# A change to a kernel

A Trainium2 kernel in raw Bass. Each change is traced through the code before it is run; then its result is given, and at the end why.

## The inputs

From the reference program:

~~~python
D_MODEL = 2048
BATCH = 1
SEQ = 256
DEPTH = 1
N_MEM = 256
NORM_EPS = 1e-6
SSD_WIDTH = D_MODEL // 2
SSD_HEAD_DIM = 64
SSD_HEADS = SSD_WIDTH // SSD_HEAD_DIM
SSD_GROUPS = 2
SSD_HEADS_PER_GROUP = SSD_HEADS // SSD_GROUPS
SSD_STATE = 128
SSD_CONV = 4
SSD_CHUNK = 128
SSD_CONV_DIM = SSD_WIDTH + 2 * SSD_GROUPS * SSD_STATE
SSD_IN = SSD_WIDTH + SSD_CONV_DIM + SSD_HEADS
RWKV_WIDTH = D_MODEL - SSD_WIDTH
RWKV_HEAD_DIM = 64
RWKV_HEADS = RWKV_WIDTH // RWKV_HEAD_DIM
RWKV_DECAY_RANK = 96
RWKV_AAA_RANK = 96
RWKV_GATE_RANK = 256
RWKV_IN = 3 * RWKV_WIDTH + RWKV_DECAY_RANK + RWKV_AAA_RANK + RWKV_GATE_RANK
RWKV_LN_EPS = 64e-5
MIX_WIDTH = SSD_WIDTH + RWKV_WIDTH
D_IN = SSD_IN + RWKV_IN
XATTN_HEADS = 4
XATTN_HEAD_DIM = D_MODEL // XATTN_HEADS
D_FF = 4 * D_MODEL
N_Q_HEADS = 16
N_KV_HEADS = 2
HEAD_DIM = 64
Q_PER_KV = N_Q_HEADS // N_KV_HEADS
WINDOW = 128
BLOCK = 128
ATTN_WIDTH = N_Q_HEADS * HEAD_DIM
KV_WIDTH = N_KV_HEADS * HEAD_DIM
SSM_GROUP = 16
def setup_inputs(seed=0):
    out = dict(first_inputs(seed))
    for name, value in second_inputs(seed + 1).items():
        if name != "x":
            out[name + "_2"] = value
    return out
def setup_inputs(seed=0):
    import zlib
    import numpy as np
    out = dict(_drawn_inputs(seed))
    spreads = {}
    factors = {'ssd_conv_b': 5.883,
     'ssd_norm_g': 4.377,
     'rwkv_w2': 6.392,
     'rwkv_a0': 3.647,
     'rwkv_k_k': 4.021,
     'rwkv_k_a': 2.707,
     'rwkv_ln_w': 7.649,
     'rwkv_ln_b': 8.0,
     'norm_x_g': 8.0,
     'norm_mem_g': 8.0,
     'norm_ffn_g': 2.973,
     'attn_norm_g_2': 6.805,
     'b_in_2': 4.392,
     'attn_sinks_2': 17.051,
     'ssm_a_re_2': 64.0,
     'ssm_a_im_2': 30.192,
     'ssm_log_dt_2': 37.48,
     'ssm_b_re_2': 41.376,
     'ssm_b_im_2': 46.216,
     'ssm_c_re_2': 42.456,
     'ssm_c_im_2': 42.584,
     'b_glu_2': 8.0,
     'ffn_norm_g_2': 3.642,
     'conv_b_2': 5.382,
     'final_norm_g_2': 7.755}
    for name, (base, spread) in spreads.items():
        noise = np.random.default_rng([zlib.crc32(name.encode()), seed]).standard_normal(out[name].shape)
        drawn = base * np.exp(spread * noise) if base else spread * noise
        out[name] = __import__('jax').numpy.asarray(drawn.astype(out[name].dtype))
    for name, factor in factors.items():
        out[name] = (out[name] * factor).astype(out[name].dtype)
    return out
~~~

## The kernel

This version passes the check below. Parts that the changes do not touch are left out, as marked.

~~~python
from contextlib import ExitStack
from dataclasses import dataclass
import numpy as np
import concourse.bass as bass
from concourse import mybir
F32 = mybir.dt.float32
F32R = mybir.dt.float32r
I32 = mybir.dt.int32
ACT = mybir.ActivationFunctionType
ALU = mybir.AluOpType
AX = mybir.AxisListType
P = 128
T = 256
D = 2048
KT = D // P
EPS = 1e-6
UNIT = 256
# ... lines 18 to 22 left out
CK = 4
RING = 4
RW = 1024 // P
# ... lines 26 to 31 left out
U_TILES = C0 + 2
# ... lines 33 to 35 left out
Q = 128
NCH = T // Q
LEVELS = 7
# ... lines 39 to 47 left out
QT = ST // 4
# ... lines 49 to 51 left out
CONST_COLS = {}
# ... lines 53 to 57 left out
def constants():
    i, j = np.arange(P)[:, None], np.arange(P)[None, :]
    lev = [((i >> (k + 1)) == (j >> (k + 1))) & (((j >> k) & 1) == 1) & (((i >> k) & 1) == 0)
# ... lines 61 to 70 left out
        self.at, self.n = {}, 0
    def add(self, name, cols):
        self.at[name] = (self.n, cols)
        self.n += cols
PARAMS = Params()
# ... lines 76 to 132 left out
def at_least(eng, s, value):
    if not (isinstance(value, int) and value < 1):
        eng.wait_ge(s, value)
# ... lines 136 to 139 left out
class Stream:
# ... lines 141 to 144 left out
        def sem(name):
            return stack.enter_context(nc.semaphore(name))
        self.x = sb("x", [P, KT, T])
        at = BASE + KT * T * 4
# ... lines 149 to 161 left out
        self.work = stack.enter_context(nc.psum_tensor("work", [P, 4, 512], F32))
# ... lines 163 to 183 left out
    def const(self, name, n=P):
        return self.consts[:, CONST_COLS[name]:CONST_COLS[name] + n]
    def par(self, name, i=None, n=1):
        at, cols = PARAMS.at[name]
# ... lines 188 to 194 left out
    def ring(self, stack, tag, parts=True, raw=None):
# ... lines 196 to 198 left out
        place = sb("raw", [P, RING, CK * UNIT])
# ... lines 200 to 239 left out
    def sp(self, eng, ph, skip=0):
# ... lines 241 to 255 left out
    def act(self, eng, phs, aside=None, emit=None, at=None, last=None, finish=True, beside=None):
        at = at or phs[-1]
# ... lines 258 to 286 left out
    def act_split(self, eng, ph, v, j, emit=None, squares=None):
# ... lines 288 to 294 left out
    def act_chunk(self, eng, ph, v, j, k):
# ... lines 296 to 300 left out
        eng.activation(self.hi[:, slot, :], self.raw[:, slot, :], ACT.Copy).then_inc(self.s_hi, 1)
# ... lines 302 to 317 left out
    def act_finish(self, eng, ph, v, s):
# ... lines 319 to 339 left out
        if kind in SPLITS:
            eng.activation(pair(ph.out, v, ph.t0)[:, :, 0, :], self.th[:, s], ACT.Copy).then_inc(done, 1)
# ... lines 342 to 352 left out
    def dve(self, eng, phs, aside=None, at=None, emit=None, last=None, finish=True, beside=None):
        at = at or phs[-1]
# ... lines 355 to 380 left out
    def split_low(self, eng, ph, v, j, k):
# ... lines 382 to 384 left out
        eng.tensor_tensor(self.lo[:, slot, :], self.raw[:, slot, :],
                          self.hi[:, slot, :].bitcast(F32), ALU.subtract).then_inc(self.s_lo, 1)
    def evacuate(self, eng, ph, v, s):
# ... lines 388 to 445 left out
        rs = self.rstd[:].unsqueeze(1).to_broadcast([P, 2, T])
        if kind == "scaled":
            eng.tensor_tensor(pair(ph.out, v, ph.t0), got, rs, ALU.mult).then_inc(self.s_free, 1)
            return
        eng.tensor_tensor(cur, got, rs, ALU.mult).then_inc(self.s_free, 1)
# ... lines 451 to 500 left out
    def pool_finish(self, eng, ph, v, s):
# ... lines 502 to 517 left out
        eng.tensor_tensor(out[:, :, 1, :], self.th[:, s], out[:, :, 0, :].bitcast(F32),
                          ALU.subtract).then_inc(self.s_pool, 1)
    def pe(self, eng, phs, beside=None):
# ... lines 521 to 528 left out
    def unit(self, eng, ph, v, j, beside=None):
# ... lines 530 to 534 left out
        for k in range(ph.nc):
# ... lines 536 to 547 left out
            for t in range(2):
                out = self.acc[:, s, t * T:(t + 1) * T]
                for q in range(CK):
# ... lines 551 to 553 left out
                    if ph.kind == "tok":
                        cols = slice(q * UNIT, (q + 1) * UNIT)
# ... lines 556 to 559 left out
                    else:
                        cols = slice(q * UNIT + t * P, q * UNIT + (t + 1) * P)
# ... lines 562 to 593 left out
    def sem(name):
        taken.append(nc.alloc_semaphore(name=name))
        return taken[-1]
# ... lines 597 to 599 left out
        self.eng, self.s, self.n = eng, s, 0
# ... lines 601 to 604 left out
def over(ap, n):
    return ap.unsqueeze(1).to_broadcast([ap.shape[0], n, ap.shape[1]])
def spread(ap, n):
    return ap.unsqueeze(2).to_broadcast([ap.shape[0], ap.shape[1], n])
def rwkv_prepare(nc, dram, s, u, b, low, lw):
    with ExitStack() as st:
        sem = semaphores(nc, st)
# ... lines 612 to 619 left out
        f1, kk, bb, kr, vt, bt, kt, sfac, xpk, zpk = (b[n] for n in (
# ... lines 621 to 623 left out
        sa, tanh = scr[:, 0:2048], scr[:, 2048:2048 + T]
# ... lines 625 to 633 left out
        cs, ex, kraw, ksq = sem("sums_ready"), sem("exps_ready"), sem("kk_raw"), sem("kk_squared")
# ... lines 635 to 641 left out
        rows = lambda hh: slice(64 * hh, 64 * hh + 64)
        def blocks(eng, c, hh, store):
            bank = (s.work, s.acc)[c][:, 2 * hh:2 * hh + 2, :].rearrange("p b n -> p (b n)")
            bank = bank.rearrange("p (g t n) -> p g t n", t=2, n=P)
            packed = dpk[:].rearrange("p (q g h t) -> p h g t q", g=8, h=2, t=2)[:, hh, 4 * c:4 * c + 4]
# ... lines 647 to 649 left out
        with nc.Block() as block:
            @block.tensor
            def _(eng):
# ... lines 653 to 697 left out
                for i, src in enumerate((bb, u[:, K0:K0 + RW, :])):
                    for j in range(RW):
                        ins = eng.transpose(s.work[:, 2 * i + j // 4, (j % 4) * P:(j % 4 + 1) * P],
                                            src[:, j, 0:Q], s.const("ident"))
                ins.then_inc(tts, 1)
            @block.scalar
            def _(eng):
# ... lines 705 to 711 left out
                eng.activation(sa, kkf, ACT.Square).then_inc(ksq, 1)
# ... lines 713 to 719 left out
                eng.wait_ge(cs, 1)
# ... lines 721 to 726 left out
                eng.activation(vts, s.work[:].rearrange("p a b -> p (a b)"), ACT.Copy).then_inc(vcp, 1)
                for c in range(NCH):
                    eng.wait_ge(scd, c + 1)
                    blocks(eng, c, 1, lambda o, i: eng.activation(o, i, ACT.Copy, scale=-1.0)).then_inc(eva, 1)
                eng.wait_ge(tts, 1)
                eng.activation(bt[:], s.work[:, 0:2, :].rearrange("p a b -> p (a b)"), ACT.Copy)
                eng.activation(kt[:], s.work[:, 2:4, :].rearrange("p a b -> p (a b)"), ACT.Copy)
            @block.vector
            def _(eng):
# ... lines 736 to 741 left out
                for i in range(2 * RW):
                    if i % 4 == 0:
                        eng.wait_ge(sg, i // 4 + 1)
                    ins = eng.tensor_tensor_scan(f1[:, i, 1:Q + 1], s.const("ones"),
                                                 decays[:, i // 2, (i % 2) * Q:(i % 2 + 1) * Q], 0.0, ALU.mult, ALU.add)
                link(ins)
                f4 = f1[:].rearrange("p (j c) q -> p j c q", c=2)
                eng.tensor_tensor(karg[:], f4[:, :, 0, Q], f4[:, :, 0, Q // 2], ALU.subtract)
                link(eng.tensor_copy(mid[:], f1[:, :, Q // 2]))
                eng.tensor_tensor(f1[:], f1[:], spread(mid[:], Q + 1), ALU.subtract)
                eng.tensor_tensor(karg[:], karg[:], mid[:].rearrange("p (j c) -> p j c", c=2)[:, :, 1],
                                  ALU.add).then_inc(cs, 1)
# ... lines 754 to 776 left out
                eng.tensor_tensor(chunks(bbf), chunks(bbf), f2[:, :, 1:Q + 1], ALU.mult)
                for c in range(NCH):
                    ins = eng.tensor_tensor(kr[:, :, c, 0, :], kk[:, :, c * Q:(c + 1) * Q], f4[:, :, c, 0:Q], ALU.mult)
# ... lines 780 to 784 left out
                eng.tensor_tensor(chunks(k), chunks(k), f2[:, :, 1:Q + 1], ALU.mult).then_inc(kht, 1)
                for c in range(NCH):
                    eng.wait_ge(scd, c + 1)
                    blocks(eng, c, 0, lambda o, i: eng.tensor_scalar(o, i, -1.0, None, ALU.mult)).then_inc(evd, 1)
                for c in range(NCH):
                    eng.tensor_tensor(kr[:, :, c, 1, :], u[:, R0:R0 + RW, c * Q:(c + 1) * Q], f4[:, :, c, 1:Q + 1],
# ... lines 791 to 794 left out
                    ins = eng.transpose(tpk[:, 496 * h:496 * h + 512], dpk[:, 512 * h:512 * h + 512])
                    link(ins)
                low_part = tpk[:].rearrange("p (k i j) -> p k i j", k=2, j=32)
                x4 = xs[:].rearrange("p (k i) c -> p k i c", k=2)
                for i in range(1, 16):
                    link(eng.tensor_tensor(tmp[:, :, 0:i, 0:i],
                                           low_part[:, :, i, 0:i].unsqueeze(2).to_broadcast([P, 2, i, i]),
                                           x4[:, :, 0:i, 0:i].rearrange("p k j c -> p k c j"), ALU.mult))
                    link(eng.tensor_reduce(x4[:, :, i, 0:i], tmp[:, :, 0:i, 0:i], AX.X, ALU.add))
                turned = dpk[:].rearrange("p (w c n) -> p w c n", w=2, n=32)
                eng.tensor_copy(turned[:, 0], xs[:].rearrange("p n c -> p c n"))
                for h in range(2):
                    ins = eng.tensor_copy(turned[:, 1, :, 16 * h:16 * h + 16], x4[:, h])
                link(ins)
                eng.transpose(xpk[:], dpk[:, 0:512])
                eng.transpose(zpk[:], dpk[:, 512:1024])
def rwkv_chunks(nc, dram, s, u, b, low, lw):
    FIRST = 4
    NL = LEVELS - FIRST
    with ExitStack() as st:
# ... lines 815 to 843 stand in the diff
                eng.dma_start(low[:], dram["g2"]).then_inc(lw, 16)
            @block.gpsimd
            def _(eng):
                for m in range(4):
# ... lines 848 to 855 stand in the diff
                            n = NL * 2 * m + 2 * (q - FIRST) + gi
# ... lines 857 to 869 stand in the diff
                for m in range(4):
                    xm = xms[m % 2]
                    mask = over(s.consts[:, CONST_COLS["upper"]:CONST_COLS["upper"] + 2 * Q], 4)
                    for n, dst, scored, masked in ((0, ab, sa, ma), (2, cr, sc, mc)):
                        for gi in range(2):
                            it = 2 * m + gi
                            eng.wait_ge(scored, it + 1)
                            at_least(eng, yr, it - 1)
                            eng.tensor_tensor(dst[:, gi].rearrange("p h a q -> p h (a q)"),
                                              banks[gi][:, n:n + 2, :].rearrange("p a (h q) -> p (a h) q", h=2),
                                              mask, ALU.mult).then_inc(masked, 1)
# ... lines 881 to 901 stand in the diff
                        for gi in range(2):
                            it = 2 * m + gi
                            eng.wait_ge(sr, it + 1)
                            for t in range(2):
                                j = 2 * (it % 4) + t
                                for hh in range(2):
                                    ins = eng.tensor_scalar(sp[rows(hh), j, hh, :],
                                                            banks[gi][rows(hh), 2, 64 * t:64 * t + 64],
                                                            sfac[rows(hh), j:j + 1], None, ALU.mult)
                            ins.then_inc(sw, 1)
            @block.scalar
            def _(eng):
                for m in range(4):
                    for q in range(FIRST, LEVELS):
# ... lines 916 to 924 stand in the diff
                                eng.activation(rh[:, gi], banks[gi][:, 0, 0:256], ACT.Copy,
                                               scale=-1.0).then_inc(rc, 1)
                    for gi in range(2):
# ... lines 928 to 934 stand in the diff
                        eng.wait_ge(yr, it + 1)
                        eng.activation(u[:, R0 + 2 * g:R0 + 2 * g + 2, c * Q:(c + 1) * Q],
                                       banks[gi][:, 1, 0:256].rearrange("p (a q) -> p a q", a=2),
                                       ACT.Copy).then_inc(yc, 1)
            @block.tensor
            def _(eng):
                def scores(m, n, src, scored):
                    toks = slice(m // 2 * Q, (m // 2 + 1) * Q)
                    for gi in range(2):
                        it = 2 * m + gi
                        bk = banks[gi]
                        if n == 0:
                            at_least(eng, yc, it - 1)
                        else:
                            at_least(eng, sw, min(it - 1, 4) + 1 if it > 1 else 0)
                        for j, hh, h in heads(it):
                            ins = eng.matmul(bk[:, n + hh, (h % 2) * 2 * Q:(h % 2 + 1) * 2 * Q], src[rows(hh), j, toks],
                                             kr[rows(hh), j, m // 2].rearrange("p a q -> p (a q)"), start=True, stop=True)
                        ins.then_inc(scored, 1)
                def products(m, gi, q):
                    it, bk, xm = 2 * m + gi, banks[gi], xms[m % 2]
                    if q < LEVELS - 1:
                        eng.wait_ge(ltr, (NL - 1) * 2 * m + 2 * (q - FIRST) + gi + 1)
                    if q == FIRST:
                        eng.wait_ge(xi, it + 1)
# ... lines 960 to 971 stand in the diff
                    it, n, bk = 2 * m + gi, NL * 2 * m + 2 * (q - FIRST) + gi, banks[gi]
                    eng.wait_ge(pc, n + 1)
                    if q == FIRST:
                        eng.wait_ge(zi, it + 1)
# ... lines 976 to 991 stand in the diff
                    for j, hh, h in sorted(heads(it)):
                        out = banks[gi][:, 0, column(h):column(h) + 64]
                        if c == 1 and hh == 0:
                            if h == 0:
                                eng.wait_ge(sw, it - 2)
                            eng.matmul(banks[gi][:, 0, column(h):column(h) + 128], kr[:, j, c, 0, :],
                                       sp[:, j].rearrange("p h n -> p (h n)"), start=True, stop=False)
                        hd = 2 * j + hh
                        ins = eng.matmul(out, cr[:, gi, h, 0, :], vt[:, c, 64 * hd:64 * hd + 64],
                                         start=c == 0, stop=c == 0 or hh == 1)
                    ins.then_inc(rr, 1)
                for m in range(4):
                    c = m // 2
                    scores(m, 0, bb, sa)
                    scores(m, 2, u[:, K0:K0 + RW, :], sc)
                    for q in range(FIRST, LEVELS - 1):
                        for gi in range(2):
                            products(m, gi, q)
                        for gi in range(2):
                            joins(m, gi, q)
                    last = LEVELS - 1
                    products(m, 0, last)
                    right_sides(m, 0)
                    products(m, 1, last)
                    joins(m, 0, last)
                    right_sides(m, 1)
                    joins(m, 1, last)
# ... lines 1019 to 1028 stand in the diff
                        eng.wait_ge(uc, it + 1)
                        for j, hh, h in heads(it):
                            hd = 2 * j + hh
                            out = banks[gi][64 * hh:64 * hh + 64, 1, (h % 2) * Q:(h % 2 + 1) * Q]
                            if c == 1:
                                eng.matmul(out, sp[:, j, hh, :], kr[:, j, c, 1, :], start=True, stop=False)
                            eng.matmul(out, us[:, gi, column(h):column(h) + 64], ab[:, gi, h, 1, :], start=c == 0, stop=False)
                            ins = eng.matmul(out, vt[:, c, 64 * hd:64 * hd + 64], cr[:, gi, h, 1, :],
                                             start=False, stop=True)
                        ins.then_inc(yr, 1)
                        if c == 0:
                            for j, hh, h in heads(it):
                                hd = 2 * j + hh
                                out = banks[gi][64 * hh:64 * hh + 64, 2, 64 * (h % 2):64 * (h % 2) + 64]
                                cols = slice(64 * hd, 64 * hd + 64)
                                eng.matmul(out, bt[:, cols], us[:, gi, column(h):column(h) + 64], start=True, stop=False)
                                ins = eng.matmul(out, kt[:, cols], vt[:, 0, cols], start=False, stop=True)
                            ins.then_inc(sr, 1)
def rwkv_output(nc, s, u, b, low, lw, wr):
    with ExitStack() as st:
        sem = semaphores(nc, st)
        g2 = low
        room = alloc(nc, st, "next_room", [P, (NEXT_RING - U_TILES * T - 2 * 1024 - 16 * (Q + 1) - 2 * RW * T)])
# ... lines 1052 to 1055 left out
        flat = lambda t: t.rearrange("p a t -> p (a t)")
        y, bonus = u[:, R0:R0 + RW, :], u[:, V0:V0 + RW, :]
        bones = s.const("half_ones")
# ... lines 1059 to 1063 left out
        cols = lambda q: slice(512 * q, 512 * q + 512)
        mixed = lambda q, part: s.a0[:, RW + 2 * q:RW + 2 * q + 2, part, :]
        with nc.Block() as block:
# ... lines 1067 to 1070 left out
            def _(eng):
# ... lines 1072 to 1078 left out
                for q in range(4):
                    eng.matmul(s.acc[:, q, :], bones, flat(y)[:, cols(q)], start=True, stop=True).then_inc(ms, 1)
                for j in range(RW):
# ... lines 1082 to 1084 left out
                    ins = eng.matmul(s.acc[0:16, 0, 0:T], s.const("sel")[:, 16 * j:16 * j + 16], kk[:, j, :],
# ... lines 1086 to 1090 left out
                for i in range(RW):
                    ins = eng.matmul(slot(s.acc, i), s.const("back", RW * P)[0:16, i * P:(i + 1) * P], inv[:],
# ... lines 1093 to 1102 left out
            def _(eng):
                eng.activation(s.eps[:, 4:5], s.eps[:, 1:2], ACT.Sqrt)
                for q in range(4):
                    eng.wait_ge(md, q + 1)
                    eng.activation(flat(kk[:])[:, cols(q)], flat(yv[:])[:, cols(q)], ACT.Square).then_inc(sq, 1)
# ... lines 1108 to 1110 left out
                for q in range(4):
                    eng.wait_ge(fin, q + 1)
                    eng.activation(mixed(q, 0), yv[:, 2 * q:2 * q + 2, :], ACT.Copy).then_inc(hi, 1)
            @block.vector
            def _(eng):
                link = Link(eng, lk)
                def low_part(q):
                    eng.wait_ge(hi, q + 1)
                    eng.tensor_tensor(mixed(q, 1), yv[:, 2 * q:2 * q + 2, :], mixed(q, 0).bitcast(F32), ALU.subtract)
                for q in range(4):
                    eng.wait_ge(ms, q + 1)
                    eng.scalar_tensor_tensor(out=flat(yv[:])[:, cols(q)], in0=s.acc[:, q, :], scalar=-1.0 / 64,
                                             in1=flat(y)[:, cols(q)], op0=ALU.mult, op1=ALU.add).then_inc(md, 1)
# ... lines 1124 to 1127 left out
                for q in range(4):
                    eng.wait_ge(vb, q + 1)
                    link(eng.tensor_tensor(flat(yv[:])[:, cols(q)], flat(yv[:])[:, cols(q)], s.acc[:, q, :], ALU.mult))
# ... lines 1131 to 1135 left out
                    eng.tensor_tensor(flat(yv[:])[:, cols(q)], flat(yv[:])[:, cols(q)], s.work[:, q, :],
# ... lines 1137 to 1141 left out
def rwkv(nc, dram, s, u, low, lw):
    wr = s.phase("w_out_r", "w_out_r", 8, 2, 2, s.a0[:, 8:16], "acc")
    with ExitStack() as st:
        b = {n: alloc(nc, st, n, shape) for n, shape in (
            ("f1", [P, 2 * RW, Q + 1]), ("kk", [P, RW, T]), ("bb", [P, RW, T]))}
# ... lines 1147 to 1154 left out
class ChunkedScan:
    LEAD = 4
    def __init__(self, nc, st, s, u, sem, wr):
# ... lines 1158 to 1173 left out
        (dtr, lk, axr, exr, ear, dar, decs, decr, xtr, xdr, bcr, bck, str_, stc, dmr, sgr, ecr, elr, mmr, cxr,
         yr, yd, sqr, smr, inr, outr, hir, pk) = (sem(n) for n in (
# ... lines 1176 to 1181 left out
        flat = lambda t: t.rearrange("p a t -> p (a t)")
        def ssd_y(eng, it):
# ... lines 1184 to 1194 left out
            ins.then_inc(yr, 1)
# ... lines 1196 to 1200 left out
        def segment(eng, it):
# ... lines 1202 to 1214 left out
            eng.matmul(segments[gi], s.const("lower"), rhs, start=True, stop=True).then_inc(sgr, 1)
        def tensor(eng, n):
# ... lines 1217 to 1229 left out
            elif n == 2:
                eng.wait_ge(dar, 1)
                eng.matmul(s.work[:, 3, 0:NH], s.const("lower"), da[:, 0, :], start=True, stop=True).then_inc(decs, 1)
# ... lines 1233 to 1253 left out
        def scalar(eng):
# ... lines 1255 to 1260 left out
            eng.activation(flat(btok[:]), s.work[:, 2, 0:2 * P], ACT.Copy).then_inc(bck, 1)
# ... lines 1262 to 1267 left out
            eng.activation(stt[:], s.work[:, 2:4, :].rearrange("p a b -> p (a b)"), ACT.Copy).then_inc(stc, 1)
# ... lines 1269 to 1287 left out
            for g in range(2):
                eng.wait_ge(outr, 3 + g)
                eng.activation(s.a0[:, 4 * g:4 * g + 4, 0, :], ys[:, 4 * g:4 * g + 4, :], ACT.Copy).then_inc(hir, 1)
# ... lines 1291 to 1297 left out
        def vector(eng):
# ... lines 1299 to 1341 left out
            def mask(it):
# ... lines 1343 to 1352 left out
            for it in range(8):
# ... lines 1354 to 1356 left out
                eng.tensor_tensor(mm[:, gi], el[:, gi], over(cbm[:, q // 2, c, :], 4), ALU.mult).then_inc(mmr, 1)
# ... lines 1358 to 1360 left out
                eng.wait_ge(yr, it + 1)
# ... lines 1362 to 1383 left out
            for g in range(2):
# ... lines 1385 to 1387 left out
                eng.tensor_tensor(s.a0[:, h, 1, :], ys[:, h, :], s.a0[:, h, 0, :].bitcast(F32),
                                  ALU.subtract).then_inc(self.low, 1)
        self.tensor, self.scalar, self.pool, self.vector = tensor, scalar, pool, vector
class MemoryNorm:
    def __init__(self, dram, s, vx, kx, scan, sem):
        self.dram, self.s, self.scan = dram, s, scan
        self.flat = vx[:].rearrange("p a n -> p (a n)")
# ... lines 1395 to 1400 left out
    def sp(self, eng, q):
# ... lines 1402 to 1404 left out
        eng.dma_start(self.flat[:, q * n:(q + 1) * n], self.dram["mem"][:, q * n:(q + 1) * n]).then_inc(self.loaded[q], 16)
# ... lines 1406 to 1449 left out
def cross_attention(nc, s, qx, kx, vx, pe_, pt, stats, a1, sem, fo):
# ... lines 1451 to 1455 left out
    bank = lambda i: (s.work if i < 4 else s.acc)[:, i % 4, :]
    raw = qx[:].rearrange("p (r a) t -> p r (a t)", r=RING)
    with nc.Block() as block:
# ... lines 1459 to 1491 left out
        def _(eng):
# ... lines 1493 to 1496 left out
            for h in range(XH):
                eng.wait_ge(trd, h + 1)
                eng.activation(pt[:, h].rearrange("p m q -> p (m q)"), bank(h), ACT.Copy).then_inc(cpd, 1)
            for n in range(8):
                eng.wait_ge(pvd, n + 1)
                eng.activation(a1[:, 2 * n:2 * n + 2, 0, :], bank(4 + n % 4).rearrange("p (a t) -> p a t", a=2),
                               ACT.Copy).then_inc(hid, 1)
        @block.vector
        def _(eng):
# ... lines 1506 to 1514 left out
            for n in range(8):
                eng.wait_ge(hid, n + 1)
                eng.tensor_tensor(a1[:, 2 * n:2 * n + 2, 1, :], bank(4 + n % 4).rearrange("p (a t) -> p a t", a=2),
                                  a1[:, 2 * n:2 * n + 2, 0, :].bitcast(F32), ALU.subtract).then_inc(lod, 1)
# ... lines 1519 to 1536 left out
def attentions(nc, dram, s, u, wr, raw):
    with ExitStack() as st:
        sem = semaphores(nc, st)
        with ExitStack() as early:
            place = alloc(nc, early, "u_place", [P, U_TILES, T])
            scan = ChunkedScan(nc, early, s, u, sem, wr)
        a1 = alloc(nc, st, "a1", [P, KT, 2, T], F32R)
        with ExitStack() as qkv:
            qx, kx = (alloc(nc, qkv, n, [P, KT, T]) for n in ("qx", "kx"))
# ... lines 1546 to 1586 left out
            with ExitStack() as xs:
# ... lines 1588 to 1591 left out
                cross_attention(nc, s, qx, kx, vx, pe_, pt, stats, a1, semaphores(nc, xs), fo)
    return a1, fo, qx[:].rearrange("p (r a) t -> p r (a t)", r=RING)
def final_norm(nc, s, g, out_dram=None):
    with ExitStack() as st, nc.Block() as block:
        sem = semaphores(nc, st)
        sm, rt, rs, nm = (sem(g + n) for n in ("_sum", "_root", "_rstd", "_normed"))
# ... lines 1598 to 1607 left out
        def _(eng):
            eng.wait_ge(rt, 1)
            eng.reciprocal(s.rstd[:], s.root[:]).then_inc(rs, 1)
            eng.wait_ge(rs, 1)
# ... lines 1612 to 1614 left out
        if out_dram is not None:
            @block.sync
            def _(eng):
                for q in range(4):
                    eng.wait_ge(nm, 4 * q + 4)
                    eng.dma_start(out_dram[:, 1024 * q:1024 * q + 1024],
                                  s.x[:, 4 * q:4 * q + 4, :].rearrange("p a t -> p (a t)")).then_inc(rs, 16)
                eng.wait_ge(rs, 65)
# ... lines 1623 to 1638 left out
        eng.scalar_tensor_tensor(out=s.x[:, kt, :], in0=s.x[:, kt, :], scalar=s.par(g, kt), in1=self.first,
                                 op0=ALU.mult, op1=ALU.mult)
class StateTables:
    def __init__(self, nc, dram, s, stack, states, sem):
        self.dram, self.s, self.states = dram, s, states
        self.cr, self.ci, self.gr, self.gi, self.tmp = (alloc(nc, stack, "t_" + n, [P, ST, 16]) for n in (
            "cr", "ci", "gr", "gi", "tmp"))
# ... lines 1646 to 1667 left out
    def act_waves(self, eng):
# ... lines 1669 to 1671 left out
        eng.activation(self.co[:], self.rc[:], ACT.Sin).then_inc(self.waves, 1)
# ... lines 1673 to 1700 left out
    def pool_factors(self, eng):
        link, em, sqs, s = self.link, self.em, self.sqs, self.s
        tt, ts = eng.tensor_tensor, eng.tensor_scalar
        abr, abi, zr, zi, t1, den = self.abr, self.abi, self.zr, self.zi, self.t1, self.den
# ... lines 1705 to 1731 left out
    def pool_tables(self, eng, half):
# ... lines 1733 to 1735 left out
        for i in range(2):
            q = 2 * half + i
            mine = slice(QT * q, QT * q + QT)
# ... lines 1739 to 1754 left out
            for k, src in enumerate((self.gr, self.gi)):
                for b in range(QT):
                    for g in range(2):
                        rows, at = slice(64 * g, 64 * g + 64), 32 * b + 16 * g
# ... lines 1759 to 1763 left out
class WindowAttention:
    BANKS = 4
    def __init__(self, s, ua, ah, pa, tab, keys, probs, small, slp, sem):
        self.s, self.ua, self.ah, self.pa = s, ua, ah, pa
        flat = tab[:].rearrange("p a b -> p (a b)")
        self.sc = [flat[:, 2048 * g:2048 * g + 2048] for g in range(3)]
# ... lines 1770 to 1869 left out
    def act(self, eng, c):
        if c == 0:
            eng.wait_ge(self.vturned, 1)
            eng.activation(self.vtk.rearrange("p m d -> p (m d)"), self.s.acc[:, 3, 0:2 * P],
                           ACT.Copy).then_inc(self.vcopied, 1)
# ... lines 1875 to 1913 left out
    def copy_probs(self, eng, g, b):
# ... lines 1915 to 1918 left out
        eng.activation(self.pt[:, g % 2, 512 * b:512 * b + 512], src, ACT.Copy).then_inc(self.copied, 1)
    def output_high(self, eng, i):
        eng.wait_ge(self.summed, i + 1)
        eng.activation(self.of_output(i, 0), self.out_bank(i).rearrange("p (a q) -> p a q", a=4),
                       ACT.Copy).then_inc(self.high, 1)
# ... lines 1924 to 1976 left out
    def maxima(self, eng, g):
        n, hs, w = self.heads(g)
        cols = slice(hs[0], hs[-1] + 1)
# ... lines 1980 to 1985 left out
        eng.tensor_tensor(self.sk[:, n, cols], sinks, mxs, ALU.subtract).then_inc(self.maxed, 1)
    def inverse_sums(self, eng, g):
        n, hs, w = self.heads(g)
        cols = slice(hs[0], hs[-1] + 1)
# ... lines 1990 to 2000 left out
    def output_low(self, eng, i):
        eng.wait_ge(self.high, i + 1)
        eng.tensor_tensor(self.of_output(i, 1), self.out_bank(i).rearrange("p (a q) -> p a q", a=4),
                          self.of_output(i, 0).bitcast(F32), ALU.subtract).then_inc(self.low, 1)
class StateSpace:
    LEAD = 4
    EACH = 9
    def __init__(self, dram, s, ua, pa, gates, window, states, tab, xr, xi, bq, sem):
# ... lines 2009 to 2080 left out
    def act_last(self, eng):
# ... lines 2082 to 2087 left out
        eng.activation(s.a0[:, 0:4, 0, :], ua[:, S2:S2 + 4, :], ACT.Copy).then_inc(self.high, 1)
    def dve_last(self, eng):
# ... lines 2090 to 2092 left out
        eng.tensor_tensor(s.a0[:, 0:4, 1, :], self.ua[:, S2:S2 + 4, :], s.a0[:, 0:4, 0, :].bitcast(F32),
                          ALU.subtract).then_inc(self.low, 1)
    def output(self, eng, q):
        eng.wait_ge(self.summed, q + 1)
        eng.scalar_tensor_tensor(out=self.ua[:, S2 + q, :], in0=self.ua[:, S2 + q, :], scalar=self.s.par("d2", q),
                                 in1=self.ybank(q), op0=ALU.mult, op1=ALU.add).then_inc(self.mixed, 1)
    def dve(self, eng, previous):
# ... lines 2100 to 2105 left out
        def one():
# ... lines 2107 to 2114 left out
        def split():
            calls[0] += 1
            while done[0] < min(chunks, self.LEAD + 4 * self.EACH * calls[0] // 64):
                one()
        for _ in range(self.LEAD):
            one()
        for q in range(4):
            er, ei = (self.tab[:, q % 2, S5_E + k * QT * T:S5_E + (k + 1) * QT * T].rearrange("p (a t) -> p a t", a=QT)
                      for k in range(2))
            xr, xi = self.xrs[q % 2], self.xis[q % 2]
            eng.wait_ge(self.tables_in[q % 2], 16 * (q // 2 + 1))
            for p in range(2):
# ... lines 2127 to 2130 left out
                pr = slice(2 * p, 2 * p + 2)
# ... lines 2132 to 2138 left out
                tt(q2, ei[:, pr], re, ALU.mult).then_inc(self.bu_read, 1)
# ... lines 2140 to 2168 left out
def feed_forwards(nc, dram, s, a1, fo, raw, out_dram, states):
    with ExitStack() as st:
        sem = semaphores(nc, st)
# ... lines 2172 to 2196 left out
        xr = reals[:, 0], reals[:, 1]
        xi = ub[:, 2 * KT - QT:2 * KT, :], ua[:, Q2:Q2 + QT, :]
# ... lines 2199 to 2206 left out
        window = WindowAttention(s, ua, ah, pa, tab, xr[0], ub[:, KT:2 * KT, :], small, slp, sem)
        space = StateSpace(dram, s, ua, pa, ps, window, states, tab, xr, xi, bq, sem)
# ... lines 2209 to 2321 left out
def alloc(nc, stack, name, shape, dt=F32):
    return stack.enter_context(nc.sbuf_tensor(name, shape, dt))
# ... lines 2324 to 2327 left out
def mixers(nc, dram, s, s_load, s_prm, s_const, s_zero):
    with ExitStack() as st:
# ... lines 2330 to 2332 left out
        with ExitStack() as rg:
# ... lines 2334 to 2345 left out
            with nc.Block() as block:
                @block.sync
                def _(eng):
                    n = KT * T // 4
                    flat = s.x[:].rearrange("p a b -> p (a b)")
                    eng.dma_start(s.prm[:], dram["prm"]).then_inc(s_prm, 16)
                    for c in range(RING):
                        eng.dma_start(flat[:, c * n:(c + 1) * n], dram["x"][:, c * n:(c + 1) * n]).then_inc(s_load[c], 16)
# ... lines 2354 to 2377 left out
def tiled(a):
    rows, cols = a.shape
# ... lines 2380 to 2387 left out
def lay_out(i):
# ... lines 2389 to 2392 left out
    def cols(a, b):
# ... lines 2394 to 2404 left out
    def rows(v):
        return np.broadcast_to(v[None, :], (P, v.shape[0]))
# ... lines 2407 to 2426 left out
    packed = np.concatenate([prm[n] for n in PARAMS.at], axis=1)
# ... lines 2428 to 2454 left out
    for part, a in enumerate((re, im)):
# ... lines 2456 to 2472 left out
~~~

## The check

Each version is built for the chip and then run in the instruction-level simulator with its race detector on. The run must end, and the outputs must be finite and agree with the reference within bounds. A version can fail by a data race, a semaphore race, a deadlock, NaN or inf, wrong values, a read of memory that it has not written, or a refusal by the build. The simulator fills memory that was never written with NaN and refuses most reads of bytes that still belong to an earlier tile.

## Change 1, to the kernel above

~~~diff
--- before.py
+++ after.py
@@ -815,29 +815,34 @@
         sem = semaphores(nc, st)
         ab = alloc(nc, st, "ab", [P, 2, 4, 2, Q])
         cr = alloc(nc, st, "cr", [P, 2, 4, 2, Q])
-        xm0, zm, pm, lt = (alloc(nc, st, n, [P, 2, 4, Q]) for n in ("xm", "zm", "pm", "lt"))
+        zm = alloc(nc, st, "zm", [P, 2, 4, Q])
+        xm0, xm1, pm, lt = (alloc(nc, st, n, [P, 2, 4, Q // 2]) for n in ("xm", "xm_next", "pm", "lt"))
         rh, us = (alloc(nc, st, n, [P, 2, 256]) for n in ("rh", "us"))
         flat = b["f1"][:].rearrange("p a q -> p (a q)")
         sp = flat[:, 0:RW * P].rearrange("p (j h n) -> p j h n", h=2, n=64)
-        xms = xm0[:], flat[:, RW * P:2 * RW * P].rearrange("p (g h q) -> p g h q", g=2, h=4)
+        xms = xm0, xm1
         bb, kr, vt, bt, kt, sfac, xpk, zpk = (b[n] for n in ("bb", "kr", "vt", "bt", "kt", "sfac", "xpk", "zpk"))
         banks = (s.work, s.acc)
-        (sa, sc, ma, mc, xi, xr, zi, zr, ltr, pr, pc, qr, rr, rc, ur, uc, yr, yc, sr, sw) = (sem(n) for n in (
+        (sa, sc, ma, mc, xi, xr, zi, zr, ltr, pr, pc, qx, qz, rr, rc, ur, uc, yr, yc, sr, sw) = (sem(n) for n in (
             "ab_scored", "cr_scored", "ab_masked", "cr_masked", "x_started", "x_ready", "z_started", "z_ready",
-            "l_ready", "lx_ready", "lx_copied", "xlx_ready", "rhs_ready", "rhs_copied", "u_ready", "u_copied",
+            "l_ready", "lx_ready", "lx_copied", "xlx_ready", "zlx_ready", "rhs_ready", "rhs_copied", "u_ready", "u_copied",
             "y_ready", "y_copied", "state_sum", "state_ready"))
-        tops = lambda name: over(s.const(name), 4)
+        own = lambda name, p: over(s.const(name)[rows(p), rows(p)], 4)
+        diagonal = ((0, 0), (2, 1), (2, 0), (0, 1), (1, 0), (3, 1), (3, 0), (1, 1))
+        place = lambda h, at: (h // 2, slice(at + 64 * (h % 2), at + 64 * (h % 2) + 64))
+        paired = lambda bk, n, at: bk[:, n:n + 2, at:at + Q].rearrange("p a (h q) -> p a h q", h=2)
+        quad = lambda t: t.rearrange("p (a h) q -> p a h q", a=2)
         rows = lambda hh: slice(64 * hh, 64 * hh + 64)
         heads = lambda it: [(2 * (it % 4) + h % 2, h // 2, h) for h in range(4)]
         column = lambda h: 64 * (2 * (h % 2) + h // 2)
-        def block_diagonal(packed, it):
+        def block_diagonal(eng, out, packed, it):
             mine = packed[:].rearrange("p (c h) -> p h c", h=32)[:, 4 * it:4 * it + 4]
-            return (mine.unsqueeze(2).to_broadcast([P, 4, 8, 16]),
-                    over(s.const("blocks"), 4).rearrange("p h (b c) -> p h b c", c=16))
-        split = lambda t: t.rearrange("p h (b c) -> p h b c", c=16)
+            for p in range(2):
+                ins = eng.tensor_tensor(out[rows(p)].rearrange("p h (b c) -> p h b c", c=16),
+                                        mine[rows(p)].unsqueeze(2).to_broadcast([64, 4, 4, 16]),
+                                        own("blocks", p).rearrange("p h (b c) -> p h b c", c=16), ALU.mult)
+            return ins
         top, end = slice(0, Q // 2), slice(Q // 2, Q)
-        upper, lower = (top, end), (end, top)
-        four = lambda bk, i: bk[:, i, :].rearrange("p (h q) -> p h q", h=4)
         with nc.Block() as block:
             @block.sync
             def _(eng):
@@ -848,8 +853,7 @@
                     for gi in range(2):
                         it = 2 * m + gi
                         at_least(eng, ur, it - 1)
-                        one, mask = block_diagonal(zpk, it)
-                        eng.tensor_tensor(split(zm[:, gi]), one, mask, ALU.mult).then_inc(zi, 1)
+                        block_diagonal(eng, zm[:, gi, :, top], zpk, it).then_inc(zi, 1)
                     for q in range(FIRST, LEVELS - 1):
                         for gi in range(2):
                             it = 2 * m + gi
@@ -857,13 +861,15 @@
                             if q == FIRST:
                                 eng.wait_ge(ma, it + 1)
                             at_least(eng, pr, n - 1)
-                            eng.tensor_tensor(lt[:, gi], ab[:, gi, :, 0, :], tops(f"lev{q}"), ALU.mult).then_inc(ltr, 1)
+                            for p in range(2):
+                                ins = eng.tensor_tensor(lt[rows(p), gi], ab[rows(p), gi, :, 0, rows(p)],
+                                                        own(f"lev{q}", p), ALU.mult)
+                            ins.then_inc(ltr, 1)
             @block.vector
             def _(eng):
                 def start_x(m):
                     for gi in range(2):
-                        one, mask = block_diagonal(xpk, 2 * m + gi)
-                        eng.tensor_tensor(split(xms[m % 2][:, gi]), one, mask, ALU.mult).then_inc(xi, 1)
+                        block_diagonal(eng, xms[m % 2][:, gi], xpk, 2 * m + gi).then_inc(xi, 1)
                 eng.memset(sp, 0.0).then_inc(sw, 1)
                 start_x(0)
                 eng.wait_ge(sw, 1)
@@ -881,21 +887,24 @@
                     for q in range(FIRST, LEVELS):
                         for gi in range(2):
                             bk = banks[gi]
-                            eng.wait_ge(qr, NL * 2 * m + 2 * (q - FIRST) + gi + 1)
+                            n = NL * 2 * m + 2 * (q - FIRST) + gi
                             if q == FIRST:
                                 eng.wait_ge(xi, 2 * m + gi + 1)
                                 eng.wait_ge(zi, 2 * m + gi + 1)
                             else:
                                 eng.wait_ge(xr, (NL - 1) * 2 * m + 2 * (q - 1 - FIRST) + gi + 1)
-                                eng.wait_ge(zr, NL * 2 * m + 2 * (q - 1 - FIRST) + gi + 1)
+                                eng.wait_ge(zr, n - 1)
                             if q < LEVELS - 1:
-                                eng.tensor_tensor(xm[:, gi], xm[:, gi], bk[:, 2, :].rearrange("p (h q) -> p h q", h=4),
+                                eng.wait_ge(qx, (NL - 1) * 2 * m + 2 * (q - FIRST) + gi + 1)
+                                eng.tensor_tensor(quad(xm[:, gi]), quad(xm[:, gi]), paired(bk, 2, 0),
                                                   ALU.subtract).then_inc(xr, 1)
-                                part = (slice(0, P), slice(0, Q))
+                                eng.wait_ge(qz, n + 1)
+                                eng.tensor_tensor(quad(zm[:, gi, :, top]), quad(zm[:, gi, :, top]), paired(bk, 2, Q),
+                                                  ALU.subtract).then_inc(zr, 1)
                             else:
-                                part = upper
-                            eng.tensor_tensor(zm[part[0], gi, :, part[1]], zm[part[0], gi, :, part[1]],
-                                              four(bk, 3)[part[0], :, part[1]], ALU.subtract).then_inc(zr, 1)
+                                eng.wait_ge(qz, n + 1)
+                                eng.tensor_scalar(zm[top, gi, :, end], bk[top, 3, 0:256].rearrange("p (h q) -> p h q", h=4),
+                                                  -1.0, None, ALU.mult).then_inc(zr, 1)
                         if q == FIRST and m < 3:
                             start_x(m + 1)
                     if m < 2:
@@ -916,9 +925,12 @@
                         for gi in range(2):
                             it, n = 2 * m + gi, NL * 2 * m + 2 * (q - FIRST) + gi
                             eng.wait_ge(pr, n + 1)
-                            at_least(eng, qr, n - 1)
-                            rs, cs = lower if q == LEVELS - 1 else (slice(0, P), slice(0, Q))
-                            eng.activation(pm[rs, gi, :, cs], four(banks[gi], 1)[rs, :, cs], ACT.Copy).then_inc(pc, 1)
+                            at_least(eng, qz, n - 1)
+                            if q < LEVELS - 1:
+                                eng.activation(quad(pm[:, gi]), paired(banks[gi], 0, 0), ACT.Copy).then_inc(pc, 1)
+                            else:
+                                eng.activation(pm[end, gi], banks[gi][end, 1, 0:256].rearrange("p (h q) -> p h q", h=4),
+                                               ACT.Copy).then_inc(pc, 1)
                             if q == LEVELS - 1:
                                 eng.wait_ge(rr, it + 1)
                                 at_least(eng, ur, it - 1)
@@ -928,7 +940,8 @@
                         it = 2 * m + gi
                         eng.wait_ge(ur, it + 1)
                         at_least(eng, yr, it - 1)
-                        eng.activation(us[:, gi], banks[gi][:, 0, 256:512], ACT.Copy).then_inc(uc, 1)
+                        eng.activation(us[:, gi].rearrange("p (h a n) -> p a h n", a=2, h=2), paired(banks[gi], 0, 256),
+                                       ACT.Copy).then_inc(uc, 1)
                     for gi in range(2):
                         it = 2 * m + gi
                         c, g = it // 4, it % 4
@@ -960,12 +973,14 @@
                         eng.wait_ge(ma, it + 1)
                     else:
                         eng.wait_ge(xr, (NL - 1) * 2 * m + 2 * (q - 1 - FIRST) + gi + 1)
-                    for h in range(4):
-                        if q < LEVELS - 1:
-                            ins = eng.matmul(bk[:, 1, h * Q:(h + 1) * Q], lt[:, gi, h, :], xm[:, gi, h, :],
+                    if q < LEVELS - 1:
+                        for h, p in diagonal:
+                            n, cols = place(h, 0)
+                            ins = eng.matmul(bk[rows(p), n, cols], lt[rows(p), gi, h, :], xm[rows(p), gi, h, :],
                                              start=True, stop=True)
-                        else:
-                            ins = eng.matmul(four(bk, 1)[end, h, top], ab[top, gi, h, 0, end], xm[top, gi, h, top],
+                    else:
+                        for h in range(4):
+                            ins = eng.matmul(bk[end, 1, 64 * h:64 * h + 64], ab[top, gi, h, 0, end], xm[top, gi, h, :],
                                              start=True, stop=True)
                     ins.then_inc(pr, 1)
                 def joins(m, gi, q):
@@ -976,16 +991,21 @@
                         eng.wait_ge(mc, it + 1)
                     else:
                         eng.wait_ge(zr, NL * 2 * m + 2 * (q - 1 - FIRST) + gi + 1)
-                    for h in range(4):
-                        if q < LEVELS - 1:
-                            eng.matmul(bk[:, 2, h * Q:(h + 1) * Q], zm[:, gi, h, :], pm[:, gi, h, :],
-                                       start=True, stop=True)
-                            ins = eng.matmul(bk[:, 3, h * Q:(h + 1) * Q], pm[:, gi, h, :], zm[:, gi, h, :],
+                    if q < LEVELS - 1:
+                        for h, p in diagonal:
+                            n, cols = place(h, 0)
+                            ins = eng.matmul(bk[rows(p), 2 + n, cols], zm[rows(p), gi, h, top], pm[rows(p), gi, h, :],
                                              start=True, stop=True)
-                        else:
-                            ins = eng.matmul(four(bk, 3)[top, h, end], pm[end, gi, h, top], zm[end, gi, h, end],
+                        ins.then_inc(qx, 1)
+                        for h, p in diagonal:
+                            n, cols = place(h, Q)
+                            ins = eng.matmul(bk[rows(p), 2 + n, cols], pm[rows(p), gi, h, :], zm[rows(p), gi, h, top],
                                              start=True, stop=True)
-                    ins.then_inc(qr, 1)
+                    else:
+                        for h in range(4):
+                            ins = eng.matmul(bk[top, 3, 64 * h:64 * h + 64], pm[end, gi, h, :], zm[end, gi, h, top],
+                                             start=True, stop=True)
+                    ins.then_inc(qz, 1)
                 def right_sides(m, gi):
                     it, c = 2 * m + gi, m // 2
                     eng.wait_ge(mc, it + 1)
@@ -1019,10 +1039,15 @@
                     for gi in range(2):
                         it = 2 * m + gi
                         eng.wait_ge(rc, it + 1)
+                        for h, p in diagonal:
+                            n, cols = place(h, 256)
+                            eng.matmul(banks[gi][rows(p), n, cols], zm[rows(p), gi, h, top],
+                                       rh[rows(p), gi, column(h):column(h) + 64], start=True, stop=p == 0)
                         eng.wait_ge(zr, NL * 2 * m + 2 * (NL - 1) + gi + 1)
                         for h in range(4):
-                            ins = eng.matmul(banks[gi][:, 0, 256 + column(h):320 + column(h)], zm[:, gi, h, :],
-                                             rh[:, gi, column(h):column(h) + 64], start=True, stop=True)
+                            n, cols = place(h, 256)
+                            ins = eng.matmul(banks[gi][end, n, cols], zm[top, gi, h, end],
+                                             rh[top, gi, column(h):column(h) + 64], start=False, stop=True)
                         ins.then_inc(ur, 1)
                     for gi in range(2):
                         it = 2 * m + gi
~~~

### Trace

1. Hunks in order.
 - Allocation: `zm` stays [P,2,4,Q]. `xm`, `xm_next`, `pm` and `lt` become [P,2,4,64]. The second x table leaves `f1`. Semaphore `qr` splits into `qx` and `qz`. Helpers `own`, `diagonal`, `place`, `paired`, `quad` are added, and `block_diagonal` now issues the instructions.
 - Pool: `zi` and `ltr` are raised by the second of two 64-partition instructions.
 - Vector: `start_x`; the x update waits on `qx`, the z update on `qz`; the last level writes `zm[top, gi, :, end]`.
 - Scalar: `pm` is read from banks 0 and 1 (last level: bank 1), and `us` from banks 0 and 1.
 - Tensor: `products` writes banks 0 and 1 at columns 0:128. `joins` writes banks 2 and 3, x at 0:128 and z at 128:256. The `ur` stage becomes eight diagonal products plus four corner products.

2. Are the helper names bound? `own` and `block_diagonal` call `rows`, defined a few lines later in the same function. Lambdas resolve it when called, inside the Block. `place` for h=3, at=0 gives (1, 64:128), and `quad` splits h into (h//2, h%2), which matches `paired`. Closed.

3. Shapes at level 4: `lt[rows(p), gi]` is [64,4,64], `ab[rows(p), gi, :, 0, rows(p)]` is [64,4,64], and `own` is [64,64] spread over four. The SBUF inputs of one instruction start all at 0 or all at 64, so no two of them start in different quadrants. Pool touches only SBUF here. `block_diagonal` gives [64,4,4,16] on every side, and `"(c h) -> p h c"` over four heads supplies the 16 columns. Closed.

4. Does the second `block_diagonal` instruction cover the first for `zi` and `xi`? On Vector the queue is strict FIFO, and the instructions write disjoint partitions. On Pool the cores are not mutually synchronised, yet each core serves its own 16 partitions of each instruction, and the second instruction's completion needs all eight cores to finish it. A core takes instructions in order. Closed.

5. Counts. NL=3. `qx` is raised at levels 4 and 5 only, so the wait `(NL-1)*2*m + 2*(q-FIRST) + gi + 1` for m=0, q=4 is 1 and 2, for q=5 is 3 and 4, and for m=1, q=4 is 5 and 6. `qz` is raised at every level: n+1 is 1,2 / 3,4 / 5,6, then 7 onwards. The `zr` wait `n - 1` at q=5, gi=0 is 1, equal to the old expression. In the last round, m=3, q=6, gi=1: n=23, `qz` 24. The tensor queue at the last level is products 0, right sides 0, products 1, joins 0, right sides 1, joins 1, so gi order holds. No deadlock appears.

6. `products` now also writes bank 0, where the a-scores lie. At q=4 it waits `eng.wait_ge(ma, it + 1)` after `xi`, so Vector has finished reading banks 0 and 1. At q=5 it waits for `xr`, which follows the `pm` copy through `pc` and `qx`. Closed.

7. At the last level `products` uses bank 1 while `right_sides` fills bank 0 columns 0:256. Scalar may be copying bank 1 at that time, which is another bank. So that stage keeps the engines on separate banks.

8. `joins` at q=4, gi=0, m=0. The tensor queue issues eight x products into `bk[rows(p), 2 + n, cols]`, n in {0,1}, cols in 0:128; the eighth does `ins.then_inc(qx, 1)`. With no wait, eight z products follow into `bk[rows(p), 2 + n, cols]`, cols in 128:256, the last raising `qz`. Banks 2 and 3 are written by both halves, on partitions 0:64 and 64:128.

9. Vector meanwhile does `eng.wait_ge(qx, ...)` with value 1, then reads `paired(bk, 2, 0)`: banks 2 and 3, columns 0:128, all 128 partitions. What orders that read against the z products? The tensor side needs only `pc` and `zi`/`mc`, waited before the x products. Vector needs only `qx`, `xi`, `zi`. `xr` is awaited by tensor later, at q=5 in `products`. No wait lies between.

10. Do disjoint columns save it? The Trainium skill's PSUM page says a TensorE write and a VectorE read on one bank and quadrant at the same time collide, even at disjoint columns of the bank, and that the hardware does not arbitrate. Here bank 2 partitions 0:32, for instance, are read by Vector while product (0,0) of the z half may write columns 128:192. The old code raised `qr` only after both halves, which closed exactly this. The conflict exists at q=4 and q=5, for both gi and all four m.

11. The `ur` stage. Diagonal products use `start=True, stop=p == 0`, and the corner products `start=False`. For p=1 the order is (2,1) bank 1, (0,1) bank 0, (3,1) bank 1, (1,1) bank 0, all on partitions 64:128. Is head 0's partial sum still marked written when its corner arrives? The PSUM page says a first matmul of a group clears the bits of the whole 2 KiB bank over the quadrants it writes. So (1,1) clears head 0's bits in bank 0, and (3,1) clears head 2's in bank 1.

12. The corner for h=0, `banks[gi][end, 0, 256:320]`, then finds clear bits and overwrites the diagonal part rather than adding. The same holds for h=2. Heads 1 and 3 are sound. So half of the heads would carry `us` rows 64:128 without their diagonal term. The unchanged `right_sides` walks `sorted(heads(it))`, finishing one pair of columns before the next start in that bank, so it does not interleave in this way.

13. Another possibility in that stage: (1,1) uses array rows 64:128 into bank 0, partitions 64:128, and the corner for h=0 uses array rows 0:64 into the same bank and quadrants. The `zr` wait does not name that product's completion. If `zr` is already met, two row tiles meet in one bank and quadrant, a second possible conflict.

14. Remaining reads. `us` is viewed as (h a n) turned to a, h, which fits `column(h)` = 64*(2*(h%2)+h//2). The last-level `zm[top, gi, :, end]` is written whole by `tensor_scalar` before the corner reads it through `zr`. The next round's `zm` top writes wait `ur`. `xm_next` is filled by `start_x(1)` before use. No unwritten read.

15. Weighing: at least two faults stand. The unordered use of banks 2 and 3 by tensor writes and the vector read after `qx` is met first, at the first joining level of the first round. The lost partial sums come later, at `ur`. The forecast is a failure reported as a PSUM bank conflict, with wrong values as the next likeliest.

Verdict before the run: it fails with a data race (chance of passing: 6 in 100).

### Result

The version failed with a data race.

~~~text
PsumBankConflict: PSUM bank conflict (core 0): DVE READ(work) and the earlier PE WRITE(work) both use PSUM bank 6, partitions 0-31, and nothing orders them: the earlier instruction is PE instruction #2465 and engine DVE is only synchronized with PE instructions through #2460.
Prior Instruction I-3294 :  PE Matmult out=[dt.float32@work_set+1216:[[2048, 64], [1, 64]]] in=[dt.float32@zm_set+128:[[1024, 64], [1, 64]], dt.float32@pm_set+64:[[512, 64], [1, 64]]] start_tensor_calc=True stop_tensor_calc=True tile_size=(64, 64) tile_position=(0, 0) 
Current Instruction I-2914 : DVE TensorTensor wait:S[xlx_ready]>=1 out=[dt.float32@xm_set:[[512, 128], [1, 256]]] in=[dt.float32@xm_set:[[512, 128], [1, 256]], dt.float32@work_set+1024:[[2048, 128], [512, 2], [1, 128]]] op=AluOpType.subtract  update:S[x_ready]++1
~~~

## Trying a fix

Steps 8 to 10 found it: `xlx_ready` stops at PE #2460, while #2465, at `work` offset 1216, writes the bank DVE reads. Separate x and z banks keep the split. Steps 11 to 13 also need mending: `start` on even heads only, and a wait before the corners.

~~~diff
--- before.py
+++ after.py
@@ -824,7 +824,7 @@
         bb, kr, vt, bt, kt, sfac, xpk, zpk = (b[n] for n in ("bb", "kr", "vt", "bt", "kt", "sfac", "xpk", "zpk"))
         banks = (s.work, s.acc)
-        (sa, sc, ma, mc, xi, xr, zi, zr, ltr, pr, pc, qx, qz, rr, rc, ur, uc, yr, yc, sr, sw) = (sem(n) for n in (
+        (sa, sc, ma, mc, xi, xr, zi, zr, ltr, pr, pc, qx, qz, rr, rc, ud, ur, uc, yr, yc, sr, sw) = (sem(n) for n in (
             "ab_scored", "cr_scored", "ab_masked", "cr_masked", "x_started", "x_ready", "z_started", "z_ready",
-            "l_ready", "lx_ready", "lx_copied", "xlx_ready", "zlx_ready", "rhs_ready", "rhs_copied", "u_ready", "u_copied",
+            "l_ready", "lx_ready", "lx_copied", "xlx_ready", "zlx_ready", "rhs_ready", "rhs_copied", "u_diagonal", "u_ready", "u_copied",
             "y_ready", "y_copied", "state_sum", "state_ready"))
         own = lambda name, p: over(s.const(name)[rows(p), rows(p)], 4)
@@ -897,8 +897,9 @@
                             if q < LEVELS - 1:
                                 eng.wait_ge(qx, (NL - 1) * 2 * m + 2 * (q - FIRST) + gi + 1)
-                                eng.tensor_tensor(quad(xm[:, gi]), quad(xm[:, gi]), paired(bk, 2, 0),
+                                eng.tensor_tensor(xm[:, gi], xm[:, gi], bk[:, 2, 0:256].rearrange("p (h q) -> p h q", h=4),
                                                   ALU.subtract).then_inc(xr, 1)
                                 eng.wait_ge(qz, n + 1)
-                                eng.tensor_tensor(quad(zm[:, gi, :, top]), quad(zm[:, gi, :, top]), paired(bk, 2, Q),
+                                eng.tensor_tensor(zm[:, gi, :, top], zm[:, gi, :, top],
+                                                  bk[:, 3, 0:256].rearrange("p (h q) -> p h q", h=4),
                                                   ALU.subtract).then_inc(zr, 1)
                             else:
@@ -994,11 +995,9 @@
                     if q < LEVELS - 1:
                         for h, p in diagonal:
-                            n, cols = place(h, 0)
-                            ins = eng.matmul(bk[rows(p), 2 + n, cols], zm[rows(p), gi, h, top], pm[rows(p), gi, h, :],
+                            ins = eng.matmul(bk[rows(p), 2, 64 * h:64 * h + 64], zm[rows(p), gi, h, top], pm[rows(p), gi, h, :],
                                              start=True, stop=True)
                         ins.then_inc(qx, 1)
                         for h, p in diagonal:
-                            n, cols = place(h, Q)
-                            ins = eng.matmul(bk[rows(p), 2 + n, cols], pm[rows(p), gi, h, :], zm[rows(p), gi, h, top],
+                            ins = eng.matmul(bk[rows(p), 3, 64 * h:64 * h + 64], pm[rows(p), gi, h, :], zm[rows(p), gi, h, top],
                                              start=True, stop=True)
                     else:
@@ -1042,7 +1041,9 @@
                         for h, p in diagonal:
                             n, cols = place(h, 256)
-                            eng.matmul(banks[gi][rows(p), n, cols], zm[rows(p), gi, h, top],
-                                       rh[rows(p), gi, column(h):column(h) + 64], start=True, stop=p == 0)
+                            ins = eng.matmul(banks[gi][rows(p), n, cols], zm[rows(p), gi, h, top],
+                                             rh[rows(p), gi, column(h):column(h) + 64], start=h % 2 == 0, stop=p == 0)
+                        ins.then_inc(ud, 1)
                         eng.wait_ge(zr, NL * 2 * m + 2 * (NL - 1) + gi + 1)
+                        eng.wait_ge(ud, it + 1)
                         for h in range(4):
                             n, cols = place(h, 256)
~~~

After `qx`, Vector reads only bank 2 while the z products fill bank 3, and `xr` and `zr` already guard reuse. In each bank and quadrant an even head comes first, so odd heads overwrite cleared columns and the corners add. The `ud` count matches `it + 1`. The risks are one more semaphore and how the simulator treats two row tiles in one bank on disjoint partitions; `products` already ran that way, so a pass is likely. Chance of passing: 80 in 100.

The patched version stopped with an error in the simulator.

~~~text
RuntimeError: I-3410: start=False matmul into work outside an open accumulation group in that PSUM bank (none started, already stopped, or the data belongs to another group): missing start=True?
~~~

### A second try, on top of the first

The run got past the bank conflict, so the first fault is gone; the mend of steps 11 to 13 fell short and raised this error. The first `start=False` product after `rc` is (1,0): head 0 on partitions 0:64 had already stopped, and `start=h % 2 == 0` opens no group for head 1. The simulator needs every `start=False` product here to find a group still open in its bank and quadrants. For product (1,1), `start=True` would cut off head 0. So each group has to close before the next opens in its bank. Heads 0 and 2 keep their early lower diagonals; after their corners close, heads 1 and 3 start with the corner and add the diagonal. A second `ud` wait orders those row tiles.

~~~diff
--- before.py
+++ after.py
@@ -1039,15 +1039,21 @@
                         it = 2 * m + gi
                         eng.wait_ge(rc, it + 1)
-                        for h, p in diagonal:
+                        for h, p in ((0, 0), (2, 0), (1, 0), (3, 0), (2, 1), (0, 1)):
                             n, cols = place(h, 256)
                             ins = eng.matmul(banks[gi][rows(p), n, cols], zm[rows(p), gi, h, top],
-                                             rh[rows(p), gi, column(h):column(h) + 64], start=h % 2 == 0, stop=p == 0)
+                                             rh[rows(p), gi, column(h):column(h) + 64], start=True, stop=p == 0)
                         ins.then_inc(ud, 1)
                         eng.wait_ge(zr, NL * 2 * m + 2 * (NL - 1) + gi + 1)
-                        eng.wait_ge(ud, it + 1)
-                        for h in range(4):
+                        eng.wait_ge(ud, 2 * it + 1)
+                        for h in (0, 2, 1, 3):
                             n, cols = place(h, 256)
                             ins = eng.matmul(banks[gi][end, n, cols], zm[top, gi, h, end],
-                                             rh[top, gi, column(h):column(h) + 64], start=False, stop=True)
+                                             rh[top, gi, column(h):column(h) + 64], start=h % 2 == 1, stop=h % 2 == 0)
+                        ins.then_inc(ud, 1)
+                        eng.wait_ge(ud, 2 * it + 2)
+                        for h in (1, 3):
+                            n, cols = place(h, 256)
+                            ins = eng.matmul(banks[gi][end, n, cols], zm[end, gi, h, top],
+                                             rh[end, gi, column(h):column(h) + 64], start=False, stop=True)
                         ins.then_inc(ur, 1)
                     for gi in range(2):
~~~

Each bank now holds one open group at a time, and every `start=False` product lands on the columns its own group opened. `ud` rises twice per `it`, matching `2 * it + 1` and `2 * it + 2`, and the Tensor engine waits only on its own earlier products, so no cycle forms. `ur` still marks the last product. What remains is a fault further on, in `us` or the y stage, that no run has yet reached. Chance of passing: 85 in 100.

The patched version passed the check.

The pass shows that both refusals are gone and that the check met no further fault in `us` or the y stage; it was not run on a chip. The patch cures the bank conflict and keeps the x update beside the z products. It gives up the early lower diagonals of heads 1 and 3. "each group has to close before the next opens in its bank" is too wide: the PSUM page makes different quadrants independent, and lets groups on disjoint columns of one quadrant be open together where only the first product there has `start`. The first try's `start=h % 2 == 0` already fits that (read from the code, not run), so the regrouping in the second try answers the simulator's rule. No run tested the `ud` waits alone. In banks 2 and 3 products of both row tiles still follow each other on different partitions with no wait: the check accepts this, AWS's rule quoted on that page keeps row tiles apart by bank, and the collision measured there is in one bank and quadrant.

## Why change 1 failed

The rule comes from the PSUM page and the message: two engines that use one bank and quadrant with nothing to order them conflict, even at disjoint columns. Before the change one semaphore, `qr`, came after both halves.

The second rule is the simulator's: a `start=False` product, issued as here with `start` and `stop` alone, needs an open group in its bank and quadrants. In PSUM itself a product without `start` overwrites where the written bit is clear and adds where it is set, so that refusal alone shows no wrong sums.

A chip would be exposed to the first fault: the PSUM page measures TensorE writes against VectorE reads in one bank and quadrant as an error, with wrong data read (not run).

The trace in hindsight. The forecast was right. Steps 8 to 10 decided it; step 10's example, product (0,0), is one of the overlapping writes, and the message names (1,0).

Step 1 gives the Tensor columns for levels 4 and 5 only: at the last level `products` writes bank 1 and `joins` bank 3, both at columns 0:256.

Step 2 is false for `block_diagonal`: it is a `def` placed after `rows`, and only `own` names `rows` ahead of its definition; the names are still bound.

Step 4 is false in "each core serves its own 16 partitions of each instruction": cores count from the operand's start, so both halves, at 0 and 64, fall to the same first four cores. Each takes its instructions in order, so the conclusion stands.

Steps 11 to 13, the cleared partial sums and the two row tiles, were not run as the change wrote them; the refusal in the first try concerns that try's own `start=h % 2 == 0`. In the patched `ur` stage no other group opens on partitions 64:128 of a bank before the open one closes, and `ud` orders the row tiles that write those partitions.

To carry over. When one completion semaphore for a batch of matmuls is split so that a reader may start after half, check that the remaining matmuls write other PSUM banks or quadrants than the reader reads, or that something else orders the two; disjoint columns of one bank do not separate the engines.
